# A change to a kernel

A Trainium2 kernel in raw Bass. Each change is traced through the code before it is run; then its result is given, and at the end why.

## The inputs

From the reference program:

~~~python
D_MODEL = 1024
BATCH = 1
SEQ = 512
DEPTH = 2
N_MIXERS = 2
N_MLA = (DEPTH + 1) // 2
N_HGRN = DEPTH // 2
MLA_HEADS = 8
MLA_Q_LORA = 512
MLA_KV_LORA = 256
MLA_NOPE = 128
MLA_ROPE = 64
MLA_V = 128
ROPE_BASE = 10000.0
ATTN_BLOCK = 128
HGRN_HEADS = 8
HGRN_DK = D_MODEL // HGRN_HEADS
HGRN_DV = D_MODEL // HGRN_HEADS
HGRN_CHUNK = 32
D_FF = 4 * D_MODEL
EPS = 1e-6
DEPTH_2 = 1
HEAD_DIM = 64
DSA_HEADS = 16
DSA_KV_DIM = 64
IDX_HEADS = 8
IDX_DIM = 32
DSA_TOPK = 256
NSA_HEADS = 16
NSA_KV_HEADS = 2
NSA_GROUP = NSA_HEADS // NSA_KV_HEADS
CMP_BLOCK = 32
CMP_STRIDE = 16
SEL_BLOCK = 64
SEL_TOPN = 4
WINDOW = 512
SSD_INNER = 2 * D_MODEL
SSD_HEAD_DIM = 64
SSD_HEADS = SSD_INNER // SSD_HEAD_DIM
SSD_GROUPS = 4
SSD_HPG = SSD_HEADS // SSD_GROUPS
SSD_STATE = 128
SSD_CONV_DIM = SSD_INNER + 2 * SSD_GROUPS * SSD_STATE
CONV_WIDTH = 4
SSD_CHUNK = 128
D_FF_2 = 4 * D_MODEL
Q_BLOCK = 128
NEG = -1e30
D_IN = sum(IN_SPLITS)
_drawn_inputs = setup_inputs
def setup_inputs(seed=0):
    out = dict(first_inputs(seed))
    for name, value in second_inputs(seed + 1).items():
        if name != "x":
            out[name + "_2"] = value
    return out
def setup_inputs(seed=0):
    import zlib
    import numpy as np
    out = dict(_drawn_inputs(seed))
    spreads = {}
    factors = {'hgrn_lb_logits': 8.0,
     'norm1_g_2': 6.174,
     'dsa_q_norm_2': 8.0,
     'dsa_k_norm_2': 8.0,
     'nsa_q_norm_2': 8.0,
     'nsa_k_norm_2': 8.0,
     'nsa_cmp_pos_2': 8.0,
     'ssd_conv_b_2': 8.0,
     'ssd_d_2': 8.0,
     'ssd_norm_g_2': 8.0,
     'norm2_g_2': 4.874}
    for name, (base, spread) in spreads.items():
        noise = np.random.default_rng([zlib.crc32(name.encode()), seed]).standard_normal(out[name].shape)
        drawn = base * np.exp(spread * noise) if base else spread * noise
        out[name] = jnp.asarray(drawn.astype(out[name].dtype))
    for name, factor in factors.items():
        out[name] = (out[name] * factor).astype(out[name].dtype)
    return out
~~~

## The kernel

This version passes the check below. Parts that the changes do not touch are left out, as marked.

~~~python
from contextlib import ExitStack
import numpy as np
import concourse.bass as bass
from concourse import mybir
P = 128
F32 = mybir.dt.float32
F32R = mybir.dt.float32r
I32 = mybir.dt.int32
ALU = mybir.AluOpType
ACT = mybir.ActivationFunctionType
AX_X = mybir.AxisListType.X
T = 512
D = 1024
NT = D // P
# ... lines 15 to 35 left out
COUNTS = [
    ("mla_in", 7), ("mla_rope", 2), ("mla_heads", 8), ("mla_o", 8),
    ("mlp0_up0", 16), ("mlp0_down0", 16), ("mlp0_up1", 16), ("mlp0_down1", 16),
    ("hgrn_heads", 32), ("hgrn_o", 8),
# ... lines 40 to 50 left out
SPLITS = [(0, FIRST["mla_rope"]), (FIRST["mla_o"], FIRST["nsa_cmp"]), (FIRST["nsa_out"], N_BLOCKS)]
# ... lines 52 to 67 left out
for _name, _n in [
    ("ident", 128), ("ones", 128), ("halves", 128), ("causal", 1280), ("tri", 128), ("chunks", 128),
# ... lines 70 to 74 left out
def tables():
# ... lines 76 to 80 left out
    put("ident", np.eye(P))
    put("ones", np.ones((P, P)))
    put("halves", (p[:, None] // 64 == p[None] // 64))
    causal = np.zeros((P, 1280), np.float32)
    for i in range(QT):
        k = np.arange(S_LEN[i])
        causal[:, CAUSAL_AT[i]:CAUSAL_AT[i] + S_LEN[i]] = np.where(k[None] <= (P * i + p)[:, None], 0.0, NEG)
    put("causal", causal)
# ... lines 89 to 104 left out
KINDS = ("squared", "summed", "total", "root", "inverse", "spread", "scaled", "added")
NORMS = {
    "norm_0": (8, 8, 1, 1, 1, 1, 8, 0), "q_lora": (4, 4, 1, 1, 1, 1, 4, 0), "kv_lora": (2, 2, 1, 1, 1, 1, 2, 0),
    "mla_o": (8, 10, 1, 1, 1, 1, 0, 8), "norm_1": (8, 8, 1, 1, 1, 1, 8, 0), "mlp0_down": (8, 8, 1, 1, 1, 1, 0, 8),
    "norm_2": (8, 8, 0, 1, 1, 1, 8, 0), "hgrn_o": (8, 10, 1, 1, 1, 1, 0, 8), "norm_3": (8, 8, 1, 1, 1, 1, 8, 0),
    "mlp1_down": (8, 8, 1, 1, 1, 1, 0, 8), "norm_4": (8, 8, 0, 1, 1, 1, 8, 0),
# ... lines 111 to 114 left out
class Memory:
    def __init__(self, nc, ctx):
# ... lines 117 to 125 left out
        self.ssum = sb("ssum", T)
# ... lines 127 to 148 left out
        self.ps = ctx.enter_context(nc.psum_tensor("ps", [P, 8 * T], F32))
    def sem(self, name):
        if name not in self.sem_of:
            self.sem_of[name] = self.new_sem(name)
        return self.sem_of[name]
    def past(self, name, kind):
        names = list(NORMS)
        return sum(NORMS[n][KINDS.index(kind)] for n in names[:names.index(name)])
    def norm_bank(self, name):
        return self.bank(6 if name.startswith("norm_") else 7)
    def bank(self, b, rows=slice(0, P)):
        return self.ps[rows, b * T:(b + 1) * T]
    def t(self, name, n, rows=slice(0, P), at=0):
        return self.tab[rows, TABS[name] + at:TABS[name] + at + n]
# ... lines 163 to 200 left out
def round_block(act, M, b, i=None, step=0, fresh=False):
    hi, _, slots = split_slot(M, b)
# ... lines 203 to 206 left out
def rest_block(dve, M, b, i=None, step=0):
    hi, lo, _ = split_slot(M, b)
    dve.wait_ge(M.sem("blocks_rounded"), (0 if i is None else i * step) + (splits_before(b) + 1))
    dve.tensor_tensor(lo, M.ring[:, b % RING, :], hi.bitcast(F32), ALU.subtract).then_inc(M.sem("blocks_split"), 1)
def wait_split(pe, M, b, i=None, step=0):
# ... lines 212 to 215 left out
def wait_block(pe, M, b, i=None, step=0):
    need = 16 * (b // RING + 1)
    pe.wait_ge(M.sem(f"weights_in{b % RING}"), need if i is None else i * (16 * step // RING) + need)
def gemm_pe(pe, M, name, tiles, per_tile, rhs, unroll, banks=4, looped=True, first_wait=None):
# ... lines 220 to 244 left out
def gemm_split_pe(pe, M, name, tiles, per_tile, hi, lo, unroll, banks=4, first_wait=None, looped=True, base=0,
                  done=0, between={}):
    used, free = M.sem("blocks_used"), M.sem(f"{name}_free")
    def tile(i, u, wait=None):
# ... lines 249 to 257 left out
                    between[u]()
                mm = split_matmul(pe, M, M.bank(base + u % banks), b, k, hi(kk), lo(kk),
                                  kk == 0, kk == per_tile * BLK - 1)
            mm.then_inc(used, 1)
    peeled = max([done] + [u + 1 for u in between])
    peeled = max(1, -(-peeled // unroll)) * unroll
    for u in range(done, peeled if looped else tiles):
        tile(None, u, first_wait if u == 0 else None)
    if looped:
        with pe.Fori(peeled // unroll, tiles // unroll) as i:
            for u in range(unroll):
                tile(i, u)
def gemm_out(eng, M, name, tiles, per_tile, unroll, banks, move, looped=True, given=False, ahead=None):
    used, free = M.sem("blocks_used"), M.sem(f"{name}_free")
    if not given:
        eng.drain().then_inc(free, banks)
    def tile(i, u):
        first = FIRST[name] + u * per_tile
        done = first + per_tile
        for blk in range(per_tile - 1):
            if ahead:
                ahead(first + blk, i, unroll * per_tile)
        eng.wait_ge(used, done if i is None else i * (unroll * per_tile) + done)
        move(u if i is None else i * unroll + u, u).then_inc(free, 1)
        if ahead:
            ahead(done - 1, i, unroll * per_tile)
    if looped:
        with eng.Fori(0, tiles // unroll) as i:
            for u in range(unroll):
                tile(i, u)
    else:
        for u in range(tiles):
            tile(None, u)
def gemm_ready(eng, M, name, tiles, banks):
    eng.wait_ge(M.sem(f"{name}_free"), banks + tiles)
def norm_act_root(act, M, name, dim):
    act.wait_ge(M.sem("norm_total"), 1 + M.past(name, "total"))
    act.activation(M.root[:, 0:QT], M.norm_bank(name)[:, 0:QT], ACT.Sqrt, bias=M.eps, scale=1.0 / dim)\
       .then_inc(M.sem("norm_root"), 1)
def norm_total_pe(pe, M, bank, src, first=True, last=True):
    for c in range(QT):
        mm = pe.matmul(bank[:, c:c + 1], src[:, c * P:(c + 1) * P], M.t("ones", 1),
                       start=(first and c == 0), stop=last, skip_group_check=True)
    return mm
def norm_spread_pe(pe, M, bank, columns):
# ... lines 303 to 308 stand in the diff
    norm_root_pe(pe, M, name)
def norm_root_pe(pe, M, name):
    pe.wait_ge(M.sem("norm_inverse"), 1 + M.past(name, "inverse"))
    norm_spread_pe(pe, M, M.norm_bank(name), lambda c: M.inv[:, c:c + 1].broadcast_to([P, P]))\
        .then_inc(M.sem("norm_spread"), 1)
def norm_dve_root(dve, M, name):
    dve.wait_ge(M.sem("norm_root"), 1 + M.past(name, "root"))
    dve.reciprocal(M.inv[:, 0:QT], M.root[:, 0:QT]).then_inc(M.sem("norm_inverse"), 1)
    dve.wait_ge(M.sem("norm_spread"), 1 + M.past(name, "spread"))
def scale_dve(dve, M, name, src, dst, gain, n):
    for k in range(n):
        dve.scalar_tensor_tensor(out=dst(k), in0=src(k), scalar=gain(k), in1=M.norm_bank(name),
                                 op0=ALU.mult, op1=ALU.mult).then_inc(M.sem("norm_scaled"), 1)
def add_norm_dve(dve, M, name, gain):
    for k in range(NT):
        dve.scalar_tensor_tensor(out=M.m[:, k, :], in0=M.m[:, k, :], scalar=gain(k),
                                 in1=M.norm_bank(name), op0=ALU.mult, op1=ALU.mult)
        dve.drain()
        dve.tensor_tensor(M.h[:, k, :], M.h[:, k, :], M.m[:, k, :], ALU.add)\
           .then_inc(M.sem("norm_added"), 1)
def att_scores_pe(pe, M, A, terms):
    for i in range(QT):
        for n, (q, k) in enumerate(terms):
            mm = pe.matmul(M.ps[:, S_AT[i]:S_AT[i] + S_LEN[i]], q[:, i * P:(i + 1) * P],
                           k[:, 0:S_LEN[i]], start=(n == 0), stop=(n == len(terms) - 1))
    mm.then_inc(M.sem(f"{A}_scores"), 1)
def att_mask_dve(dve, M, A, V, n, base, mask, scale):
    dve.wait_ge(M.sem(f"{A}_scores"), base + (n + 1))
    dve.memset(V.inv[:, n % 2, :], 0.0)
    for i in range(QT):
        s = V.p[n % 2][:, CAUSAL_AT[i]:CAUSAL_AT[i] + S_LEN[i]]
        dve.tensor_tensor_reduce(s, M.ps[:, S_AT[i]:S_AT[i] + S_LEN[i]], mask(i), scale, -3.0e38,
                                 ALU.add, ALU.max, V.top[:, n % 2, i:i + 1])
    dve.drain()
    dve.tensor_scalar(V.ntop[:, n % 2, :], V.top[:, n % 2, :], -1.0, None, ALU.mult)\
       .then_inc(M.sem(f"{A}_masked"), 1)
def att_exp_act(act, M, A, V, n, base):
    act.wait_ge(M.sem(f"{A}_masked"), base + (n + 1))
    for i in range(QT):
        s = V.p[n % 2][:, CAUSAL_AT[i]:CAUSAL_AT[i] + S_LEN[i]]
        e = act.activation(s, s, ACT.Exp, bias=V.ntop[:, n % 2, i:i + 1], scale=1.0,
                           accum_out=V.sum[:, n % 2, i:i + 1])
    e.then_inc(M.sem(f"{A}_exp"), 1)
def att_divide_dve(dve, M, A, V, n, base, gate=None):
    dve.wait_ge(M.sem(f"{A}_exp"), base + (n + 1))
# ... lines 354 to 362 left out
def att_turn_pe(pe, M, A, V, n, base):
    pe.wait_ge(M.sem(f"{A}_probs"), base + (n + 1))
    for k in range(QT):
        for i in range(k, QT):
            at = 3 * T + PT_AT[k] + (i - k) * P
            s = V.p[n % 2][:, CAUSAL_AT[i] + k * P:CAUSAL_AT[i] + (k + 1) * P]
            mm = pe.transpose(M.ps[:, at:at + P], s, M.t("ident", P))
# ... lines 370 to 375 left out
def att_out_pe(pe, M, A, V, n, base, values, bank, rows=slice(0, P)):
# ... lines 377 to 391 left out
def to_m_act(act, M, name, per_tile, unroll, banks, ahead=None):
    squared, summed = M.sem("norm_squared"), M.sem("norm_summed")
    def move(t, u):
        act.wait_ge(summed, t + (1 + M.past(name, "summed")))
        act.activation(M.sq[:, u % 2, :], M.bank(u % banks), ACT.Square).then_inc(squared, 1)
        return act.activation(tile_at(M.m, t), M.bank(u % banks), ACT.Copy)
    gemm_out(act, M, name, NT, per_tile, unroll, banks, move, looped=False, ahead=ahead)
    norm_act_root(act, M, name, D)
def to_m_dve(dve, M, name, ahead=None):
    squared, summed = M.sem("norm_squared"), M.sem("norm_summed")
    dve.memset(M.ssum[:, :], 0.0)
    dve.drain().then_inc(summed, 2)
    for t in range(NT):
        dve.wait_ge(squared, t + 1 + M.past(name, "squared"))
        dve.tensor_tensor(M.ssum[:, :], M.ssum[:, :], M.sq[:, t % 2, :], ALU.add)
        dve.drain().then_inc(summed, 1)
# ... lines 408 to 491 left out
def mla_pe(pe, M, R):
    def total(name, n):
        pe.wait_ge(M.sem("norm_summed"), n + M.past(name, "summed"))
        norm_total_pe(pe, M, M.norm_bank(name), M.ssum).then_inc(M.sem("norm_total"), 1)
    def first_total():
        pe.wait_ge(M.sem("inputs_in"), 16)
        total("norm_0", NT)
    mla_in_pe(pe, M, {(2, 4): first_total, (3, 4): lambda: norm_root_pe(pe, M, "norm_0"),
                      (5, 2): lambda: total("q_lora", 4), (6, 0): lambda: norm_root_pe(pe, M, "q_lora")})
    pe.wait_ge(M.sem("norm_scaled"), 4 + M.past("q_lora", "scaled"))
    pe.wait_ge(M.sem("mla_in_free"), 6)
    for pair in range(4):
        b, at = FIRST["mla_rope"] + pair // 2, 4 * (pair % 2)
        if pair % 2 == 0:
            wait_block(pe, M, b)
        for k in range(4):
            mm = pe.matmul(M.bank(ROPE_BANK[pair]), block_tile(M, b, at + k), R.proj[:, k, :],
                           start=(k == 0), stop=(k == 3))
        mm.then_inc(M.sem("blocks_used" if pair % 2 else "rope_pairs"), 1)
        if pair == 0:
            total("kv_lora", 2)
        if pair == 1:
            norm_root_pe(pe, M, "kv_lora")
    pe.wait_ge(M.sem("norm_scaled"), 2 + M.past("kv_lora", "scaled"))
    pe.wait_ge(M.sem("mla_in_free"), 7)
    def head(h):
        b = FIRST["mla_heads"] + h
        wait_block(pe, M, b)
        for k in range(4):
            pe.matmul(M.bank(0), block_tile(M, b, k), R.proj[:, k, :], start=(k == 0), stop=(k == 3))
        for k in range(2):
            pe.matmul(M.bank(1), block_tile(M, b, 4 + k), R.proj[:, 4 + k, :], start=(k == 0), stop=(k == 1))
        if h == 0:
            pe.wait_ge(M.sem("rope_read"), 2)
        for t in range(QT):
            for k in range(2):
                mm = pe.matmul(M.bank(2)[:, t * P:(t + 1) * P], R.proj[:, 4 + k, t * P:(t + 1) * P],
                               block_tile(M, b, 6 + k), start=(k == 0), stop=(k == 1))
        mm.then_inc(M.sem("blocks_used"), 1)
    def scores(h):
        pe.wait_ge(M.sem("mla_heads_free"), h + 1)
        if h == 0:
            pe.wait_ge(M.sem("rope_turned"), 5)
        half = slice(0, P)
        att_scores_pe(pe, M, "mla", [(R.q[:, h % 2, :], R.k[:, h % 2, :]),
                                     (R.qr[half, h // 2, :], R.krz[:, h % 2, :])])
    head(0)
    scores(0)
    for h in range(MLA_H):
        if h + 1 < MLA_H:
            pe.wait_ge(M.sem("mla_masked"), h + 1)
            head(h + 1)
        att_turn_pe(pe, M, "mla", R.att, h, 0)
        if h + 1 < MLA_H:
            scores(h + 1)
        if h:
            pe.wait_ge(M.sem("mla_y"), h)
# ... lines 549 to 555 stand in the diff
    act.wait_ge(M.sem("x_in"), 16)
    high = lambda k: act.activation(M.a_hi[:, k, :], M.h[:, k, :], ACT.Copy, scale=gain(k))\
        .then_inc(M.sem("tile_rounded"), 1)
    high(0)
    round_block(act, M, 0, fresh=True)
    for k in range(1, NT):
        high(k)
    round_block(act, M, 1, fresh=True)
    for k in range(NT):
        if k >= 2:
            act.wait_ge(M.sem("norm_summed"), k - 1 + M.past("norm_0", "summed"))
        act.activation(M.sq[:, k % 2, :], M.h[:, k, :], ACT.Square).then_inc(M.sem("norm_squared"), 1)
        if k in (2, 4):
            round_block(act, M, 1 + k // 2, fresh=True)
    round_block(act, M, 4)
    norm_act_root(act, M, "norm_0", D)
    for b in (5, 6):
        round_block(act, M, b)
    def square(name, n, first, dim):
        for k in range(n):
            act.wait_ge(M.sem("mla_in_free"), first + k + 1)
            if k >= 2:
                act.wait_ge(M.sem("norm_summed"), k - 1 + M.past(name, "summed"))
            act.activation(M.sq[:, k % 2, :], R.proj[:, first + k, :], ACT.Square).then_inc(M.sem("norm_squared"), 1)
        norm_act_root(act, M, name, dim)
    square("q_lora", 4, 0, 512)
    rope_tables_act(act, M, R)
    act.wait_ge(M.sem("mla_in_free"), 7)
    rope_swap_act(act, R, 0, R.proj[:, 6, :]).then_inc(M.sem("rope_read"), 1)
    square("kv_lora", 2, 4, 256)
    for pair in range(4):
        if pair % 2:
            act.wait_ge(M.sem("blocks_used"), FIRST["mla_rope"] + pair // 2 + 1)
        else:
            act.wait_ge(M.sem("rope_pairs"), pair // 2 + 1)
        if pair:
            act.wait_ge(M.sem("rope_turned"), pair)
        rope_swap_act(act, R, pair + 1, M.bank(ROPE_BANK[pair])).then_inc(M.sem("rope_read"), 1)
    def head(h):
        act.wait_ge(M.sem("blocks_used"), FIRST["mla_heads"] + h + 1)
        act.activation(R.q[:, h % 2, :], M.bank(0), ACT.Copy)
        act.activation(R.k[:, h % 2, :], M.bank(1), ACT.Copy)
        act.activation(R.v[:, h % 2, :], M.bank(2), ACT.Copy)
        act.drain().then_inc(M.sem("mla_heads_free"), 1)
    head(0)
    att_exp_act(act, M, "mla", R.att, 0, 0)
    for h in range(MLA_H):
# ... lines 603 to 609 left out
        for j in MLA_O_AT.get(h, ()):
            round_block(act, M, FIRST["mla_o"] + j, fresh=True)
    to_m_act(act, M, "mla_o", 1, 4, 4, round_ahead(act, M))
MLA_O_AT = {5: (0,), 6: (1,), 7: (2, 3)}
def mla_dve(dve, M, R):
# ... lines 615 to 635 left out
    dve.tensor_copy(R.scale, M.norm_bank("norm_0"))
# ... lines 637 to 641 left out
    def total(name, k):
        deferred_sum_dve(dve, M, name, k)
# ... lines 644 to 646 left out
    for t in range(4):
        project(t)
        if t:
            total("q_lora", t - 1)
    rest(6)
    total("q_lora", 3)
# ... lines 653 to 658 left out
    for k in range(2):
        total("kv_lora", k)
# ... lines 661 to 674 left out
    mask = lambda i: M.t("causal", S_LEN[i], at=CAUSAL_AT[i])
# ... lines 676 to 680 left out
    for h in range(MLA_H):
# ... lines 682 to 686 left out
        for j in MLA_O_AT.get(h, ()):
            rest(FIRST["mla_o"] + j)
    low_y(MLA_H - 1)
    to_m_dve(dve, M, "mla_o", rest_ahead(dve, M))
    add_norm_deferred_dve(dve, M, "mla_o", lambda k: M.c("gains", 8 + k), "norm_1", lambda k: M.c("gains", 16 + k))
# ... lines 692 to 701 left out
def deferred_tile_act(act, M, norm, k, gain):
    act.activation(M.a_hi[:, k, :], M.h[:, k, :], ACT.Copy, scale=gain(k)).then_inc(M.sem("tile_rounded"), 1)
    if k >= 2:
        act.wait_ge(M.sem("norm_summed"), k - 1 + M.past(norm, "summed"))
# ... lines 706 to 711 left out
def deferred_sum_dve(dve, M, norm, k):
    dve.wait_ge(M.sem("norm_squared"), k + 1 + M.past(norm, "squared"))
    if k == 0:
        dve.tensor_copy(M.ssum[:, :], M.sq[:, 0, :])
    else:
        dve.tensor_tensor(M.ssum[:, :], M.ssum[:, :], M.sq[:, k % 2, :], ALU.add)
    dve.drain().then_inc(M.sem("norm_summed"), 1)
def add_norm_deferred_dve(dve, M, branch, gain_m, norm, gain):
    for k in range(NT + 1):
        if k < NT:
            dve.scalar_tensor_tensor(out=M.m[:, k, :], in0=M.m[:, k, :], scalar=gain_m(k),
                                     in1=M.norm_bank(branch), op0=ALU.mult, op1=ALU.mult)
# ... lines 724 to 729 left out
def norm_total_once_pe(pe, M, norm):
    pe.wait_ge(M.sem("norm_summed"), NT + M.past(norm, "summed"))
    norm_total_pe(pe, M, M.norm_bank(norm), M.ssum).then_inc(M.sem("norm_total"), 1)
def split_norm_dve(dve, M, name, src, gain, hi, lo, before=None):
    def scale(k):
        if before:
            before(k)
        dve.scalar_tensor_tensor(out=M.sq[:, k % 2, :], in0=src(k), scalar=gain(k), in1=M.norm_bank(name),
# ... lines 738 to 752 left out
def split_input_dve(dve, M, name, gain, lo, before=None):
# ... lines 754 to 772 left out
def mlp_pe(pe, M, name, norm, a_lo):
    total = lambda: norm_total_once_pe(pe, M, norm)
    spread = lambda: norm_root_pe(pe, M, norm)
    for part in range(2):
        hi, lo = lambda k: M.a_hi[:, k, :], lambda k: a_lo[:, k, :]
        if part == 0 and name != "ff":
            first_tiles_pe(pe, M, f"{name}_up0", norm, a_lo)
            total()
            gemm_split_pe(pe, M, f"{name}_up0", HALF, 1, hi, lo, 4, done=4, between={4: spread})
        elif part == 0:
            gemm_split_pe(pe, M, f"{name}_up0", HALF, 1, hi, lo, 4, first_wait=wait_scaled(pe, M, norm),
                          between={1: total, 2: spread})
# ... lines 785 to 793 left out
def hidden_act(act, M, name, part, root=None):
# ... lines 795 to 808 left out
def hidden_dve(dve, M, name, part, norm, root=False):
    first = FIRST[f"{name}_up{part}"]
    def tile(i, u):
        dve.wait_ge(M.sem(f"{name}_up{part}_free"), u + 5 if i is None else i * 4 + (u + 5))
        t = u if i is None else i * 4 + u
        dve.tensor_tensor(M.ssum[:, :], M.sq[:, u % 2, :], M.norm_bank(norm), ALU.mult)
        dve.drain()
        dve.tensor_tensor(M.ssum[:, :], M.ssum[:, :], M.ssum[:, :], ALU.mult)
        dve.drain()
        split_dve(dve, M.ssum[:, :], tile_at(M.hid_hi, t), tile_at(M.hid_lo, t)).then_inc(M.sem(f"{name}_hidden"), 1)
# ... lines 819 to 872 left out
def mlp_dve(dve, M, name, gain, norm):
# ... lines 874 to 880 left out
    dve.memset(M.ssum[:, :], 0.0)
    dve.drain()
    def add(i, u):
# ... lines 884 to 888 left out
        dve.tensor_tensor(M.ssum[:, :], M.ssum[:, :], M.sq[:, u % 2, :], ALU.add)
        dve.drain().then_inc(M.sem("norm_summed"), 1)
# ... lines 891 to 925 left out
    t = [R.tmp[:, n, :] for n in range(5)]
    dve.tensor_tensor(t[0], l0, l1, ALU.max)
    dve.drain()
    dve.tensor_tensor(t[1], l0, t[0], ALU.subtract)
    dve.tensor_tensor(t[2], l1, t[0], ALU.subtract)
    dve.drain().then_inc(M.sem("small_ready"), 1)
    dve.wait_ge(M.sem("small_done"), 2)
    dve.tensor_tensor(t[3], t[1], t[2], ALU.add)
    dve.drain()
    dve.reciprocal(t[4], t[3])
    dve.drain()
    dve.tensor_tensor(t[1], t[1], t[4], ALU.mult)
    dve.tensor_tensor(t[2], t[2], t[4], ALU.mult)
    dve.drain()
    dve.tensor_tensor(t[2], t[2], t[1], ALU.add)
    dve.drain()
    dve.tensor_tensor(R.lb, t[2], t[1], ALU.subtract)
    dve.drain()
    dve.tensor_scalar(R.one_lb, R.lb, -1.0, 1.0, ALU.mult, ALU.add)
    dve.memset(R.kz, 0.0)
    dve.memset(R.masked, 0.0)
    dve.drain()
def hgrn_pe(pe, M, R):
    used = M.sem("blocks_used")
    readers = ["hg_banks_free", "hg_banks_free", "hg_v", "hg_gate_free"]
    def project(j, i, ahead, between=None):
        b = FIRST["hgrn_heads"] + 4 * ahead + j
        pe.wait_ge(M.sem("blocks_split"), i * 4 + (splits_before(b) + 1))
        if ahead:
            pe.wait_ge(M.sem(readers[j]), i + 1)
        for k in range(BLK):
            if j == 0 and not ahead:
                wait_scaled(pe, M, "norm_2")(k)
            if k == 4 and between:
                between()
            mm = split_matmul(pe, M, M.bank(j), b, k, M.a_hi[:, k, :], M.a_lo[:, k, :], k == 0, k == 7)
        mm.then_inc(used, 1)
    def turn_values(i, ahead):
        pe.wait_ge(M.sem("hg_vt"), i + (ahead + 1))
        for t in range(QT):
            s = slice(t * P, (t + 1) * P)
            mm = pe.transpose(M.bank(2)[:, s], R.vt[:, s], M.t("ident", P))
        mm.then_inc(M.sem("hg_v_turned"), 1)
    def states(tt, bank):
        for r in range(4):
# ... lines 971 to 979 stand in the diff
            .then_inc(M.sem("hg_spread"), 1)
    def head(i, nxt, prev):
        if nxt:
            project(0, i, 1, (lambda: total(i - 1)) if prev else None)
            project(1, i, 1, (lambda: spread(i - 1)) if prev else None)
        elif prev:
            total(i - 1)
            spread(i - 1)
        pe.wait_ge(M.sem("hg_rel"), i + 1)
        if prev:
            pe.wait_ge(M.sem("hg_y"), i)
        for t in range(QT):
            s = slice(t * P, (t + 1) * P)
            mm = pe.matmul(M.bank(4)[:, s], R.k_rel[:, s], R.q_rel[:, s], start=True, stop=True)
        mm.then_inc(M.sem("hg_pairs"), 1)
        pe.wait_ge(M.sem("hg_dec"), i + 1)
        for t in range(QT):
            s = slice(t * P, (t + 1) * P)
            mm = pe.transpose(M.bank(5)[:, s], R.k_dec[:, s], M.t("ident", P))
# ... lines 999 to 1004 stand in the diff
        states(1, 5)
        def last_states():
            pe.wait_ge(M.sem("hg_chained"), i * 4 + 1)
            states(2, 6)
            pe.wait_ge(M.sem("hg_chained"), i * 4 + 2)
            states(3, 5)
        if nxt:
            project(3, i, 1, last_states)
# ... lines 1013 to 1018 stand in the diff
            s = slice(t * P, (t + 1) * P)
            pe.matmul(M.bank(4)[:, s], R.v[:, s], R.masked[:, s], start=(t == 0), stop=False,
                      skip_group_check=True)
            for r in range(4):
                c = 4 * t + r
                w = slice(c * CH, (c + 1) * CH)
                mm = pe.matmul(M.bank(4)[:, w], R.state[:, c, :], R.q_dec[:, w], start=False, stop=(c == N_CH - 1),
                               skip_group_check=True)
        mm.then_inc(M.sem("hg_out"), 1)
    for j in range(4):
        project(j, 0, 0)
    turn_values(0, 0)
    head(0, True, False)
# ... lines 1032 to 1042 stand in the diff
        act.wait_ge(M.sem("blocks_used"), i * 4 + (FIRST["hgrn_heads"] + 4 * ahead + 3))
        act.activation(R.vt, M.bank(2), ACT.Copy).then_inc(M.sem("hg_vt"), 1)
    def values(i, ahead):
        act.wait_ge(M.sem("hg_v_turned"), i + (ahead + 1))
        act.activation(R.v, M.bank(2), ACT.Copy).then_inc(M.sem("hg_v"), 1)
    def round_next(i, ahead, j):
        b = FIRST["hgrn_heads"] + 4 * (ahead + 1) + j
        round_block(act, M, b, None if isinstance(i, int) else i, 4)
    def front(i, ahead):
        act.wait_ge(M.sem("blocks_used"), i * 4 + (FIRST["hgrn_heads"] + 4 * (ahead + 1)))
        act.activation(R.f, M.bank(1), ACT.Sigmoid).then_inc(M.sem("hg_sig"), 1)
        act.activation(R.sq, M.bank(0), ACT.Sigmoid).then_inc(M.sem("hg_sig"), 1)
        act.activation(R.sg, M.bank(3), ACT.Sigmoid).then_inc(M.sem("hg_sig"), 1)
        if not ahead:
            values(i, 0)
            for j in range(3):
                round_next(i, 0, j)
        act.wait_ge(M.sem("hg_f"), i + (ahead + 1))
        act.activation(R.logf, R.f, ACT.Ln).then_inc(M.sem("hg_logf"), 1)
        round_next(i, ahead, 3)
        act.wait_ge(M.sem("hg_diffs"), i + (ahead + 1))
        act.activation(R.e_ref, R.d_ref, ACT.Exp).then_inc(M.sem("hg_exp"), 1)
        act.activation(R.e_neg, R.d_ref, ACT.Exp, scale=-1.0).then_inc(M.sem("hg_exp"), 1)
        act.activation(R.e_last, R.d_last, ACT.Exp).then_inc(M.sem("hg_exp"), 1)
        act.activation(R.e_b, R.b, ACT.Exp).then_inc(M.sem("hg_exp"), 1)
    def body(i, nxt):
        act.wait_ge(M.sem("hg_keys_turned"), i + 1)
        for r in range(4):
            rows = slice(32 * r, 32 * r + 32)
            act.activation(R.kz[rows, r, :], M.bank(5, rows), ACT.Copy)
        act.drain().then_inc(M.sem("hg_keys_kept"), 1)
        if nxt:
            round_next(i, 1, 0)
            round_next(i, 1, 1)
            keep_values(i, 1)
            round_next(i, 1, 2)
            front(i, 1)
        act.wait_ge(M.sem("hg_out"), i + 1)
        act.activation(M.sq[:, 0, :], M.bank(4), ACT.Square).then_inc(M.sem("hg_squared"), 1)
        if nxt:
            values(i, 1)
        act.wait_ge(M.sem("hg_total"), i + 1)
        act.activation(M.root[:, 0:QT], M.bank(7)[:, 0:QT], ACT.Sqrt, bias=M.eps, scale=1.0 / P)\
           .then_inc(M.sem("hg_root"), 1)
    keep_values(0, 0)
# ... lines 1088 to 1091 left out
    to_m_act(act, M, "hgrn_o", 1, 4, 4, round_ahead(act, M))
def hgrn_dve(dve, M, R):
# ... lines 1094 to 1102 left out
        dve.wait_ge(M.sem("hg_sig"), i * 3 + (3 * ahead + 1))
# ... lines 1104 to 1106 left out
        dve.wait_ge(M.sem("hg_sig"), i * 3 + (3 * ahead + 3))
# ... lines 1108 to 1171 left out
    to_m_dve(dve, M, "hgrn_o", rest_ahead(dve, M))
    add_norm_deferred_dve(dve, M, "hgrn_o", lambda k: M.c("gains", 40 + k), "norm_3",
# ... lines 1174 to 1177 left out
def head_norms_pe(pe, M, name, n):
    for k in range(n):
# ... lines 1180 to 1183 left out
        mm.then_inc(M.sem("norm_summed"), 1)
# ... lines 1185 to 1192 left out
def head_norms_act(act, M, name, srcs):
    for k, src in enumerate(srcs):
        if k >= 2:
            act.wait_ge(M.sem("norm_summed"), k - 1 + M.past(name, "summed"))
        act.activation(M.sq[:, k % 2, :], src, ACT.Square).then_inc(M.sem("norm_squared"), 1)
    n = len(srcs)
    act.wait_ge(M.sem("norm_summed"), n + M.past(name, "summed"))
# ... lines 1200 to 1222 left out
class Pairs:
    def __init__(self, M, name, unroll, q, view, staged, kinds, y, before, more=None):
# ... lines 1225 to 1230 left out
        self.before = before
# ... lines 1232 to 1258 left out
    def pe(self, pe, M, extra=None):
# ... lines 1260 to 1275 left out
        def turn(i, n, half):
            pe.wait_ge(M.sem(f"{A}_probs"), i * (2 * per) + (2 * n + half + 1))
            for piece, tiles in enumerate(PIECES):
# ... lines 1279 to 1281 left out
                for k in tiles:
                    for t in range(k, QT):
                        at = (PIECE_BANK + c % 2) * T + PIECE_AT[k][1] + (t - k) * P
                        s = V.p[2 * (n % 2) + half][:, CAUSAL_AT[t] + k * P:CAUSAL_AT[t] + (k + 1) * P]
                        mm = pe.transpose(M.ps[:, at:at + P], s, M.t("ident", P))
                mm.then_inc(M.sem(f"{A}_turned"), 1)
        def out(i, n):
# ... lines 1289 to 1291 left out
            first, last = kind == 0, kind == len(self.kinds) - 1
# ... lines 1293 to 1299 left out
            for k in (0, 1, 3, 2):
                piece, at = PIECE_AT[k]
                for half in range(2):
                    mm = pe.matmul(M.ps[HALVES[half], PAIR_OUT * T + k * P:(PAIR_OUT + 1) * T],
                                   values[:, k * P + 64 * half:k * P + 64 * half + 64],
                                   V.pt[n % 2][half][piece][:, at:at + PT_LEN[k]],
                                   start=(first and k == 0), stop=(last and k == 2), skip_group_check=True)
# ... lines 1307 to 1356 left out
    def dve(self, dve, M, gate=None):
# ... lines 1358 to 1421 left out
def branch_out_dve(dve, M, name, per_tile, unroll, before, first=False, last=False):
    dve.drain().then_inc(M.sem(f"{name}_free"), 2)
    before()
    with dve.Fori(0, NT // unroll) as i:
        for u in range(unroll):
# ... lines 1427 to 1434 left out
            else:
                dve.tensor_tensor(M.ssum[:, :], M.bank(2 * (u % 2) + 1), M.sq[:, u % 2, :], ALU.mult)
                dve.drain()
                dve.tensor_tensor(m, m, M.ssum[:, :], ALU.add)
            dve.drain().then_inc(M.sem(f"{name}_free"), 1)
            rest_block(dve, M, FIRST[name] + u * (1 + per_tile) + per_tile + 2, i, unroll * (1 + per_tile))
            if last:
# ... lines 1442 to 1449 left out
class Dsa:
    def __init__(self, M):
# ... lines 1452 to 1461 left out
        for _ in range(4):
# ... lines 1463 to 1466 left out
        last, at = M.carve(at, T)
        self.view = PairView(p, [[pt(15), pt(18)], [pt(21), [b[:, 2, :], b[:, 3, :], last]]], small)
# ... lines 1469 to 1474 left out
def dsa_pe(pe, M, R):
# ... lines 1476 to 1488 left out
    for n, src in enumerate((R.value_t, R.proj[:, 5, :])):
        for t in range(QT):
            mm = pe.transpose(M.bank(2 + n)[:, t * P:(t + 1) * P], src[:, t * P:(t + 1) * P], M.t("ident", P))
# ... lines 1492 to 1542 left out
def dsa_ready_dve(dve, M, R):
    dve.memset(R.ikz, 0.0)
    dve.tensor_copy(R.mask[:, 0:P], M.t("causal", P))
    dve.drain().then_inc(M.sem("zeroed"), 1)
def dsa_dve(dve, M, R):
# ... lines 1548 to 1551 left out
    for i in range(1, QT):
        s = R.mask[:, CAUSAL_AT[i]:CAUSAL_AT[i] + S_LEN[i]]
        for h in range(IDX_H):
            dve.wait_ge(M.sem("dsa_relu"), n + 1)
            dve.scalar_tensor_tensor(out=s, in0=R.relu[:, n % 2, 0:S_LEN[i]], scalar=R.iw[:, i, h:h + 1],
                                     in1=s if h else M.t("causal", S_LEN[i], at=CAUSAL_AT[i]),
# ... lines 1558 to 1576 left out
def dsa_pool(pool, M, R):
    rows = M.residual.rearrange("(k p) t -> p k t", p=P)
    for n in range(2):
        tiles = slice(4 * n, 4 * n + 4)
        pool.wait_ge(M.sem("norm_added"), 4 * n + 4 + M.past("mlp1_down", "added"))
# ... lines 1582 to 1587 left out
class Nsa:
    def __init__(self, M):
# ... lines 1590 to 1608 left out
        self.view = PairView([p0, p1, more[:, 0:1280], more[:, 1280:2560]],
                             [[[pt[:, 0:512], pt[:, 512:1024], pt[:, 1024:1280]], [b[:, 3, :], b[:, 5, :], b[:, 6, :]]],
                              [[M.sq[:, 0, :], M.sq[:, 1, :], M.ssum],
# ... lines 1612 to 1627 left out
        self.pairs = Pairs(M, "nsa", 2, self.q, self.view, self.staged,
                           [(self.ks, self.val_s, lambda half: self.masks[:, half, :]),
                            (self.kw, self.val_w, lambda half: M.t("causal", 1280))], self.y, PAIRS, self.stage_pt)
# ... lines 1631 to 1635 left out
def nsa_pe(pe, M, R):
# ... lines 1637 to 1649 left out
    for n, src in enumerate((R.vs, R.vw, R.ng)):
        for t in range(QT):
            mm = pe.transpose(M.bank(n)[:, t * P:(t + 1) * P], src[:, t * P:(t + 1) * P], M.t("ident", P))
    mm.then_inc(M.sem("turned_in"), 1)
    pe.wait_ge(M.sem("small_kept"), 2)
    pe.transpose(M.bank(3)[:, 0:P], R.vcmp.rearrange("p a b -> p (a b)"), M.t("ident", P))\
# ... lines 1656 to 1666 left out
    for n in range(4):
# ... lines 1668 to 1670 left out
        for j in range(4):
            mm = pe.transpose(M.bank(4 + n % 2)[:, j * P:(j + 1) * P], R.p[:, n, j * P:(j + 1) * P], M.t("ident", P))
# ... lines 1673 to 1719 left out
def nsa_dve(dve, M, R):
# ... lines 1721 to 1767 left out
        dve.tensor_reduce(R.part, p.rearrange("p (j x) -> p x j", j=4), AX_X, ALU.add)
        dve.drain()
        part = R.part.rearrange("p (i n) -> p i n", n=32)
        dve.tensor_tensor(z, z, part, ALU.add)
        g = R.gates[:, 8 * half + 4 * quad:8 * half + 4 * quad + 4, :].rearrange("p j i -> p (j i)")
        dve.tensor_tensor(rows16(p), rows16(p), wide(g), ALU.mult)
        dve.drain().then_inc(M.sem("nsa_cmp_gated"), 1)
    dve.tensor_reduce(R.imp, R.z[:, :, 0:32].rearrange("p g (j m) -> p g j m", m=4), AX_X, ALU.add)
    dve.drain()
    dve.tensor_tensor(R.imp, R.imp, R.z[:, :, 4:36:4], ALU.add)
    dve.drain()
    bias = M.t("sel_bias", 32).rearrange("p (i j) -> p i j", j=SEL_N)
    for g in range(2):
        dve.tensor_tensor(R.imp[:, 4 * g:4 * g + 4, :], R.imp[:, 4 * g:4 * g + 4, :], bias, ALU.add)
    dve.drain()
    for r in range(8):
        own = R.imp[:, r, :].unsqueeze(2).broadcast_to([P, 8, 8])
        other = R.imp[:, r, :].unsqueeze(1).broadcast_to([P, 8, 8])
        square = lambda x: x.rearrange("p (a b) -> p a b", b=8)
        dve.tensor_tensor(square(R.gt[:, r, :]), other, own, ALU.is_gt)
        dve.tensor_tensor(square(R.eq[:, r, :]), other, own, ALU.is_equal)
    dve.drain()
    dve.tensor_tensor(R.eq, R.eq, M.t("before", 64).unsqueeze(1).broadcast_to([P, 8, 64]), ALU.mult)
    dve.drain()
    dve.tensor_tensor(R.gt, R.gt, R.eq, ALU.add)
    dve.drain()
    dve.tensor_reduce(R.rank, R.gt.rearrange("p r (j a) -> p (r j) a", a=8), AX_X, ALU.add)
    dve.drain()
    dve.tensor_scalar(R.rank, R.rank, 3.5, NEG, ALU.is_gt, ALU.mult)
    dve.drain()
    for g in range(2):
        for i in range(QT):
            n = 2 * (i + 1)
            sel = R.rank[:, (4 * g + i) * 8:(4 * g + i) * 8 + n].unsqueeze(2).broadcast_to([P, n, 64])
            blocks = lambda x: x.rearrange("p (b k) -> p b k", k=64)
            dve.tensor_tensor(blocks(R.masks[:, g, CAUSAL_AT[i]:CAUSAL_AT[i] + S_LEN[i]]),
                              blocks(M.t("causal", S_LEN[i], at=CAUSAL_AT[i])), sel, ALU.add)
    dve.drain()
    def gate(i, u, half, kind):
        at = i * 2 + (16 * (kind + 1) + 8 * half + u)
        return tile_at(R.gates, at)
    R.pairs.dve(dve, M, gate)
    branch_out_dve(dve, M, "nsa_out", 1, 2, lambda: split_y_dve(dve, M, "nsa", R.y))
def input_norm_pe(pe, M, name):
    for k in range(NT):
# ... lines 1813 to 1819 stand in the diff
    for k in range(NT):
        if after:
            act.wait_ge(M.sem("norm_added"), k + 1 + M.past(after, "added"))
        if k >= 2:
            act.wait_ge(M.sem("norm_summed"), k - 1 + M.past(name, "summed"))
        act.activation(M.sq[:, k % 2, :], M.h[:, k, :], ACT.Square).then_inc(M.sem("norm_squared"), 1)
    if fill:
        fill()
    act.wait_ge(M.sem("norm_summed"), NT + M.past(name, "summed"))
    act.activation(M.root[:, 0:QT], M.norm_bank(name)[:, 0:QT], ACT.Sqrt, bias=M.eps, scale=1.0 / D)\
       .then_inc(M.sem("norm_root"), 1)
STEPS = 10
N_STATE = QT - 1
class Ssd:
    def __init__(self, M):
        tiles = [M.big[:, n, :] for n in range(16)]
        at = 0
        for _ in range(21):
            t, at = M.carve(at, T)
            tiles.append(t)
        take = lambda n: [tiles.pop(0) for _ in range(n)]
        self.conv = [take(6), take(6)]
        self.gate = [take(4), take(4)]
        self.x_tok = take(4)
        self.b_tok, self.cb = take(2)
        self.decay = take(2)
        self.c_dec = take(2)
        self.state = [None] + take(3)
        self.xw = self.decay + self.c_dec[0:1]
        small = take(4)
        self.sig = [M.sq[:, 0, :], M.sq[:, 1, :]]
        self.acum, self.dt = small[0:2]
        self.acol = small[2][:, 0:128].rearrange("p (c h) -> p c h", c=QT)
        self.dtc = small[2][:, 128:256].rearrange("p (c h) -> p c h", c=QT)
        self.to_end = small[2][:, 256:384].rearrange("p (c h) -> p c h", c=QT)
        self.chunk_decay = small[2][:, 384:512].rearrange("p (c h) -> p c h", c=QT)
        self.a = small[3][:, 0:2]
        self.y = M.big[:, 16:32, :]
def ssd_block(g, s):
    return FIRST["ssd_in"] + 1 + STEPS * g + s
def head_cols(x, e):
    return x[:, e * 64:(e + 1) * 64]
def ssd_pe(pe, M, R):
    used = M.sem("blocks_used")
    ones_row = lambda k: M.t("ident", 1, at=k).broadcast_to([P, P])
# ... lines 1865 to 1872 left out
    def turn(g):
# ... lines 1874 to 1877 left out
        for c in range(QT):
            s = slice(c * P, (c + 1) * P)
            mm = pe.transpose(M.bank(2)[:, s], cv[4][:, s], M.t("ident", P))
        mm.then_inc(M.sem("ssd_b_turned"), 1)
        for c in range(QT):
            s = slice(c * P, (c + 1) * P)
            for k in range(4):
                mm = pe.transpose(M.bank(3 + c)[:, k * P:(k + 1) * P], cv[k][:, s], M.t("ident", P))
# ... lines 1886 to 1912 left out
        bank = 6 if pair % 2 == 0 else 3
# ... lines 1914 to 1927 left out
    for n, src in enumerate((R.acum, R.dt)):
        for c in range(QT):
            mm = pe.transpose(M.bank(2 + n)[:, c * P:(c + 1) * P], src[:, c * P:(c + 1) * P], M.t("ident", P))
# ... lines 1931 to 1952 left out
    norm_pe(pe, M, "ssd_norm", 16)
    branch_out_pe(pe, M, "ssd_out", M.hid_lo, M.hid_hi, 2, 4,
                  lambda blk: pe.wait_ge(M.sem("norm_scaled"), BLK * (blk + 1) + M.past("ssd_norm", "scaled")))
def ssd_act(act, M, R):
# ... lines 1957 to 1980 left out
    def squares(s):
        for k in ssd_squares(s):
            act.wait_ge(M.sem("ssd_y"), k + 1)
            if k >= 2:
                act.wait_ge(M.sem("norm_summed"), k - 1 + M.past("ssd_norm", "summed"))
# ... lines 1986 to 2023 left out
def ssd_dve(dve, M, R):
# ... lines 2025 to 2090 left out
    def sums(s):
        for k in ssd_squares(s):
            dve.wait_ge(M.sem("norm_squared"), k + 1 + M.past("ssd_norm", "squared"))
            if k == 0:
                dve.tensor_copy(M.ssum[:, :], M.sq[:, 0, :])
            else:
                dve.tensor_tensor(M.ssum[:, :], M.ssum[:, :], M.sq[:, k % 2, :], ALU.add)
            dve.drain().then_inc(M.sem("norm_summed"), 1)
# ... lines 2099 to 2168 left out
    branch_out_dve(dve, M, "ssd_out", 2, 4, scale, last=True)
# ... lines 2170 to 2202 left out
def to_h_dve(dve, M, name, per_tile, unroll, banks, looped=True, ahead=None, base=0, given=False):
# ... lines 2204 to 2206 left out
    gemm_out(dve, M, name, NT, per_tile, unroll, banks, move, looped=looped, ahead=ahead, given=given)
# ... lines 2208 to 2253 left out
        deferred_low_dve(dve, M, "norm_5", k, gain)
    deferred_sum_dve(dve, M, "norm_5", NT - 1)
    for k in range(1, RING):
        rest_block(dve, M, FIRST["ff_up0"] + k)
    dve.drain().then_inc(M.sem("ff_down0_free"), 2)
    hidden_dve(dve, M, "ff", 0, "norm_5")
    to_h_dve(dve, M, "ff_down0", 2, 2, 2, ahead=rest_ahead(dve, M), base=DOWN, given=True)
    dve.drain().then_inc(M.sem("ff_down1_free"), 2)
    hidden_dve(dve, M, "ff", 1, "norm_5")
    def ahead(b, i, step):
        if b + RING < N_BLOCKS:
            rest_block(dve, M, b + RING)
    to_h_dve(dve, M, "ff_down1", 2, 2, 2, looped=False, ahead=ahead, base=DOWN, given=True)
def program(nc, wall, cols, tabs, pos, x, out, residual):
    with ExitStack() as ctx:
        M = Memory(nc, ctx)
        M.residual = residual
        M.eps = EPS
        mla = Mla(M)
        hgrn = Hgrn(M)
        dsa = Dsa(M)
        nsa = Nsa(M)
        ssd = Ssd(M)
        block = ctx.enter_context(nc.Block())
        @block.sync
        def _(sp):
            sp.dma_start(mla.pos, pos.partition_broadcast(P).rearrange("p a t -> p (a t)"))\
              .then_inc(M.sem("columns_in"), 16)
            sp.dma_start(M.col[:, :], cols).then_inc(M.sem("columns_in"), 16)
            sp.dma_start(M.h[:, :, :], x.rearrange("(k p) t -> p k t", p=P)).then_inc(M.sem("x_in"), 16)
            stream_weights(sp, M, wall, N_BLOCKS, lambda: sp.dma_start(M.tab[:, :], tabs).then_inc(M.sem("inputs_in"), 16))
        @block.gpsimd
        def _(pool):
            pool.wait_ge(M.sem("inputs_in"), 16)
            dsa_pool(pool, M, dsa)
            pool.wait_ge(M.sem("nsa_cmp_kept"), 4)
            pairs_pool(pool, M, nsa.pairs, "nsa_norm", 11)
            ssd_pool(pool, M, ssd)
            pool.wait_ge(M.sem("blocks_used"), FIRST["mix_out"] - 2)
            pool.dma_start(M.h[:, :, :], residual.rearrange("(k p) t -> p k t", p=P))\
                .then_inc(M.sem("residual_in"), 16)
            pool.wait_ge(M.sem("ff_down1_free"), NT + 2)
            pool.dma_start(out.rearrange("(k p) t -> p k t", p=P), M.h[:, :, :]).then_inc(M.sem("out_done"), 16)
            pool.wait_ge(M.sem("out_done"), 16)
        @block.tensor
# ... lines 2299 to 2309 stand in the diff
            ssd_pe(pe, M, ssd)
            tail_pe(pe, M)
        @block.scalar
        def _(act):
            mla_act(act, M, mla)
            mlp_act(act, M, "mlp0", "norm_1", "mla_o", lambda k: M.c("gains", 16 + k))
            input_norm_act(act, M, "norm_2", "mlp0_down")
            split_input_act(act, M, "norm_2")
            hgrn_act(act, M, hgrn)
            mlp_act(act, M, "mlp1", "norm_3", "hgrn_o", lambda k: M.c("gains", 48 + k))
            input_norm_act(act, M, "norm_4", "mlp1_down")
            dsa_act(act, M, dsa)
            nsa_act(act, M, nsa)
            ssd_act(act, M, ssd)
            tail_act(act, M)
        @block.vector
        def _(dve):
            mla_dve(dve, M, mla)
            mlp_dve(dve, M, "mlp0", lambda k: M.c("gains", 24 + k), "norm_1")
            norm_dve_root(dve, M, "norm_2")
            split_input_dve(dve, M, "norm_2", lambda k: M.c("gains", 32 + k), M.a_lo)
            hgrn_dve(dve, M, hgrn)
            mlp_dve(dve, M, "mlp1", lambda k: M.c("gains", 56 + k), "norm_3")
            dsa_ready_dve(dve, M, dsa)
            norm_dve_root(dve, M, "norm_4")
            split_input_dve(dve, M, "norm_4", lambda k: M.c("norm1", k), M.a2_lo,
                            lambda k: dve.wait_ge(M.sem(f"residual_out{k // 4}"), 16))
            dsa_dve(dve, M, dsa)
            nsa_dve(dve, M, nsa)
            ssd_dve(dve, M, ssd)
            tail_dve(dve, M)
def pack(w, n_order=None, k_first=False):
    K, N = w.shape
    t = w.reshape(K // P, P, N // P, P).transpose(2, 0, 1, 3)
    return t.reshape(-1, P, P)
def lay_weights(v):
    wall = np.zeros((N_BLOCKS, P, BLK * P), np.float32)
    def put(name, tiles):
        n = dict(COUNTS)[name]
        tiles = np.asarray(tiles)
        full = np.zeros((n * BLK, P, P), np.float32)
        full[:len(tiles)] = tiles
        wall[FIRST[name]:FIRST[name] + n] = full.reshape(n, BLK, P, P).transpose(0, 2, 1, 3).reshape(n, P, BLK * P)
    def put_mlp(name, up, down):
        up, down = pack(up).reshape(2, -1, P, P), pack(down).reshape(NT, 2, -1, P, P)
# ... lines 2355 to 2366 left out
    put("mla_o", pack(v["mla_w_o"][0]))
# ... lines 2368 to 2371 left out
    put("hgrn_o", pack(v["hgrn_w_o"][0]))
# ... lines 2373 to 2388 left out
    both = np.zeros((32, 2, P, P), np.float32)
# ... lines 2390 to 2453 left out
~~~

## The check

Each version is built for the chip and then run in the instruction-level simulator with its race detector on. The run must end, and the outputs must be finite and agree with the reference within bounds. A version can fail by a data race, a semaphore race, a deadlock, NaN or inf, wrong values, a read of memory that it has not written, or a refusal by the build. The simulator fills memory that was never written with NaN and refuses most reads of bytes that still belong to an earlier tile. The race detector takes semaphore waits and drains, with what follows from them, as order. Queue order serves between TensorE's matmuls and transposes, except in the row-tile case below; on another engine it does not order a compute instruction's write after an earlier compute instruction's read, whatever the distance. It also counts as data races, when nothing orders them, two engines on one PSUM bank and 32-partition quadrant, reads included; two matmuls from different row tiles of one tiling mode into one bank and quadrant; and two Pool instructions in which different Q7 cores both read or both write the same 16 partitions, the cores being counted from each operand's start partition. A wait on an engine's compute instruction covers its earlier compute instructions. Most reads of SBUF or PSUM bytes last written under another tensor's name are refused, padding included.

## Change 1, to the kernel above

~~~diff
--- before.py
+++ after.py
@@ -303,6 +303,15 @@
     for c in range(QT):
         mm = pe.matmul(bank[:, c * P:(c + 1) * P], columns(c), M.t("ident", P), start=True, stop=True)
     return mm
+def idle_pe(pe, M, bank, n):
+    for _ in range(n):
+        pe.matmul(M.bank(bank)[:, 0:256], M.t("ident", P), M.t("causal", 256), start=True, stop=True)
+def branch_norm_pe(pe, M, name, n, bank):
+    idle_pe(pe, M, bank, 3)
+    pe.wait_ge(M.sem("norm_summed"), n + M.past(name, "summed"))
+    norm_total_pe(pe, M, M.norm_bank(name), M.ssum).then_inc(M.sem("norm_total"), 1)
+    idle_pe(pe, M, bank, 2)
+    norm_root_pe(pe, M, name)
 def norm_pe(pe, M, name, n):
     pe.wait_ge(M.sem("norm_summed"), n + M.past(name, "summed"))
     norm_total_pe(pe, M, M.norm_bank(name), M.ssum).then_inc(M.sem("norm_total"), 1)
@@ -549,7 +558,8 @@
         att_out_pe(pe, M, "mla", R.att, h, 0, lambda k: R.v[:, h % 2, k * P:(k + 1) * P], 6)
     gemm_split_pe(pe, M, "mla_o", NT, 1, lambda k: M.a_hi[:, k, :], lambda k: M.a_lo[:, k, :], 4,
                   first_wait=lambda k: pe.wait_ge(M.sem("mla_y"), k + 1))
-    norm_pe(pe, M, "mla_o", NT + 2)
+    branch_norm_pe(pe, M, "mla_o", NT + 2, 4)
+    idle_pe(pe, M, 4, 7)
 def mla_act(act, M, R):
     gain = lambda k: M.c("gains", k)
     act.wait_ge(M.sem("columns_in"), 32)
@@ -971,9 +981,13 @@
             mm = pe.matmul(M.bank(bank)[:, r * P:(r + 1) * P], R.kz[:, r, tt * P:(tt + 1) * P],
                            R.v[:, tt * P:(tt + 1) * P], start=True, stop=True)
         mm.then_inc(M.sem("hg_chunk_states"), 1)
-    def total(i):
+    def total(i, last=False):
+        if last:
+            idle_pe(pe, M, 0, 8)
         pe.wait_ge(M.sem("hg_squared"), i + 1)
         norm_total_pe(pe, M, M.bank(7), M.sq[:, 0, :]).then_inc(M.sem("hg_total"), 1)
+        if last:
+            idle_pe(pe, M, 0, 2)
     def spread(i):
         pe.wait_ge(M.sem("hg_inverse"), i + 1)
         norm_spread_pe(pe, M, M.bank(7), lambda c: M.inv[:, c:c + 1].broadcast_to([P, P]))\
@@ -999,6 +1013,8 @@
         mm.then_inc(M.sem("hg_keys_turned"), 1)
         if nxt:
             project(2, i, 1)
+        else:
+            idle_pe(pe, M, 0, 5)
         pe.wait_ge(M.sem("hg_v"), i + 1)
         pe.wait_ge(M.sem("hg_keys_kept"), i + 1)
         states(0, 6)
@@ -1013,6 +1029,7 @@
             turn_values(i, 1)
         else:
             last_states()
+            idle_pe(pe, M, 0, 4)
         pe.wait_ge(M.sem("hg_chained"), i * 4 + 4)
         pe.wait_ge(M.sem("hg_pairs_masked"), i + 1)
         for t in range(QT):
@@ -1032,11 +1049,13 @@
     with pe.Fori(1, MLA_H - 1) as i:
         head(i, True, True)
     head(7, False, True)
-    total(7)
+    total(7, True)
     spread(7)
+    idle_pe(pe, M, 0, 7)
     pe.wait_ge(M.sem("hg_y_split"), 8)
     gemm_split_pe(pe, M, "hgrn_o", NT, 1, lambda k: R.y_hi[:, k, :], lambda k: R.y_lo[:, k, :], 4)
-    norm_pe(pe, M, "hgrn_o", NT + 2)
+    branch_norm_pe(pe, M, "hgrn_o", NT + 2, 4)
+    idle_pe(pe, M, 4, 7)
 def hgrn_act(act, M, R):
     hgrn_bounds_act(act, M, R)
     def keep_values(i, ahead):
@@ -1813,7 +1832,9 @@
         pe.wait_ge(M.sem("norm_squared"), k + 1 + M.past(name, "squared"))
         mm = norm_total_pe(pe, M, M.norm_bank(name), M.sq[:, k % 2, :], first=(k == 0), last=(k == NT - 1))
         mm.then_inc(M.sem("norm_summed"), 1)
+        idle_pe(pe, M, 0, 1)
     norm_root_pe(pe, M, name)
+    idle_pe(pe, M, 0, 5)
 def wait_scaled(pe, M, name):
     return lambda k: pe.wait_ge(M.sem("norm_scaled"), k + 1 + M.past(name, "scaled"))
 def input_norm_act(act, M, name, after, fill=None):
@@ -2299,11 +2320,13 @@
         def _(pe):
             mla_pe(pe, M, mla)
             mlp_pe(pe, M, "mlp0", "norm_1", M.a_lo)
-            norm_pe(pe, M, "mlp0_down", NT)
+            branch_norm_pe(pe, M, "mlp0_down", NT, 0)
+            idle_pe(pe, M, 0, 5)
             input_norm_pe(pe, M, "norm_2")
             hgrn_pe(pe, M, hgrn)
             mlp_pe(pe, M, "mlp1", "norm_3", M.a_lo)
-            norm_pe(pe, M, "mlp1_down", NT)
+            branch_norm_pe(pe, M, "mlp1_down", NT, 0)
+            idle_pe(pe, M, 0, 5)
             input_norm_pe(pe, M, "norm_4")
             dsa_pe(pe, M, dsa)
             nsa_pe(pe, M, nsa)
~~~

### Trace

1. Hunks in order.
 - Helpers: `idle_pe` issues n fp32 matmuls into columns 0:256 of a given bank from `ident` and `causal`; `branch_norm_pe` is `norm_pe` with three idles before the `norm_summed` wait and two after the total.
 - MLA tail: `norm_pe` becomes `branch_norm_pe(..., 4)`, then seven idles in bank 4.
 - `total(i, last=False)`: for `last`, eight idles in bank 0 before the wait and two after.
 - `head`, not `nxt`: five idles in bank 0 after the key transposes.
 - `head`, not `nxt`: four more after `last_states()`.
 - HGRN tail: `total(7, True)`, seven idles in bank 0, `branch_norm_pe(..., 4)`, seven idles in bank 4.
 - `input_norm_pe`: one idle in bank 0 per tile, five at the end.
 - `program`: both MLP down norms use bank 0, then five idles.
 No semaphore is added and no wait removed.

2. Is the new matmul legal and are its operands written? `M.t("ident", P)` is [128,128] and `M.t("causal", 256)` is [128,256]. The output is 256 fp32 columns, 1024 of 2048 bytes, inside one bank. Operands and output start at partition 0. `first_total` runs `pe.wait_ge(M.sem("inputs_in"), 16)` early in MLA, ahead of every idle, and PE issues later work behind it. `tables()` fills `ident` with an eye and `causal` with 0 or `NEG`. The product is the causal table, whose lowest value, -1e30, is finite. Neither operand is a value any printed line rewrites.

3. Semaphore counts. `idle_pe` carries no `then_inc`. In `branch_norm_pe` the total still increments `norm_total` once and `norm_root_pe` increments `norm_spread` once. In `input_norm_pe`, `mm.then_inc(M.sem("norm_summed"), 1)` precedes the idle, so the increment stays on the real total. The `NORMS` counts hold. `total(i - 1)` inside the Fori uses the default `last=False`; `head(7, False, True)` is the only call with `nxt` false, so the two `else` branches run once each.

4. MLA, bank 4. Does another engine read bank 4 when the first three idles run ahead of `norm_summed`? `gemm_split_pe(..., "mla_o", ..., 4, ...)` uses `banks=4`, base 0, so ACT reads banks 0 to 3 in `to_m_act`. The norm is in bank 7 (`norm_bank` gives 7 for names not starting with `norm_`). Bank 4 was earlier a landing place of `att_turn_pe` (`3 * T + PT_AT`). The gemm's `first_wait` takes `mla_y` up to 8 at k=7; head 7's y comes from the attention output, which uses the transposed probabilities after they were copied out. The copy-out lines are left out, but the y values consume its result. Masking of the last scores precedes `mla_probs`. So nothing reads bank 4 any longer.

5. Seven idles in bank 4 after the spread: DVE then reads bank 7 in `add_norm_deferred_dve`, ACT has finished banks 0 to 3 or reads bank 7 for the root. None is bank 4. The next MLP's use of bank 4 comes later on the same PE queue; the Trainium skill's tensor-engine page says matmuls start and complete in program order.

6. Head 7, five idles in bank 0. Bank 0 received head 7's q projection from `project(0, 6, 1)`. Readers: ACT `act.activation(R.sq, M.bank(0), ACT.Sigmoid)`, and DVE forming q. Before the idles PE has passed `hg_rel` >= 8 and `hg_dec` >= 8. `R.q_rel` for head 7 cannot exist before bank 0 was turned into q, and DVE takes the sigmoids through `hg_sig`, so ACT's read is behind it too. Could DVE reread bank 0 for `q_dec` after `hg_rel`? The DVE lines are left out. The design frees banks 0 and 1 together by `hg_banks_free`, which `project(0, i, 1)` awaits before `hg_rel` of the same head is awaited, so the free is not meant to depend on late work. The printed lines show no later reader.

7. Four idles after `last_states()` and ten in `total(7, True)`: bank 0 again. In those intervals PE's real work is in banks 4, 5, 6 and 7; ACT reads bank 4 (`Square`) and bank 7 (`Sqrt`). `front` for a next head does not run. The start flag in `idle_pe` clears bits only in bank 0: the Trainium skill's PSUM page puts the zero region at the one 2 KiB bank. The open accumulation in bank 4 (`start=(t == 0)`, then `start=False`) is untouched.

8. HGRN output. The seven idles in bank 0 precede the gemm; its tile 0 begins with `kk == 0` as start, so the -1e30 residue is overwritten over all 512 columns. Then `branch_norm_pe(..., 4)`: bank 4 held head 7's output. ACT's Square of it is covered by `hg_squared` >= 8, and DVE's y by `hg_y_split` >= 8, both awaited before the gemm. The gemm itself uses banks 0 to 3. The last seven idles in bank 4 have no reader.

9. MLP down norms, bank 0. The first three idles run before `norm_summed`, when down tiles may still be being read. Which banks are those? The `mlp_pe` down calls and the value of `DOWN` are left out. In the printed tail, `dve.drain().then_inc(M.sem("ff_down0_free"), 2)` is given before `hidden_dve` even reads the up tiles, with `base=DOWN` and two banks, so down banks are apart from up's four (base 0). `hidden_dve` waits `u + 5`, which fits four up banks. If the two MLPs follow that layout, bank 0 is an up bank, and every up read in bank 0 precedes the hidden tiles that each down tile contracts over. The call choosing 0 here, and 4 after gemms in banks 0 to 3, agrees with this. If instead these downs were based at 0, this would collide with the last reads; no printed line shows that.

10. `input_norm_pe`: totals accumulate in bank 6 with `start` only at k=0; the idle between k and k+1 starts in bank 0, so bank 6 bits survive. ACT squares come from SBUF `M.h`, and the scaling reads bank 6. HGRN and DSA write bank 0 later from PE. Nothing waits on an idle, so each idle only adds finite PE time and no cycle forms.

11. Weighing: no semaphore, SBUF tile or real accumulation changes; the added writes are scratch. The riskiest are the three unguarded idles in bank 0 before `mlp0_down`'s wait; the closing evidence is `base=DOWN` with the early `ff_down0_free` grant, which separates down from up. Next is bank 0 in head 7, closed by the wait `pe.wait_ge(M.sem("hg_rel"), i + 1)`. The forecast is that the version passes, with a PSUM race the remaining possibility.

Verdict before the run: it passes the check (chance of passing: 86 in 100).

### Result

The version passed the check. It also gave the right result on a Trainium2 chip.

## Why change 1 passed

A near version failed with a data race:

~~~text
PsumBankConflict: PSUM bank conflict (core 0): PE WRITE(ps) and the earlier DVE READ(ps) both use PSUM bank 0, partitions 0-31, and nothing orders them: the earlier instruction is DVE instruction #778 and engine PE is only synchronized with DVE instructions through #774.
Prior Instruction I-14400 : DVE TensorTensor wait:S[hg_sig]>=R[DVE_tmp_14397] out=[dt.float32@big_50_set:[[16384, 128], [1, 512]]] in=[dt.float32@big_50_set:[[16384, 128], [1, 512]], dt.float32@ps_set:[[4096, 128], [1, 512]]] op=AluOpType.mult 
[cut]
~~~

From that version to this one:

~~~diff
--- before.py
+++ after.py
@@ -998,7 +998,6 @@
             project(1, i, 1, (lambda: spread(i - 1)) if prev else None)
         elif prev:
-            total(i - 1, True)
+            total(i - 1)
             spread(i - 1)
-            idle_pe(pe, M, 0, 3)
         pe.wait_ge(M.sem("hg_rel"), i + 1)
         if prev:
~~~

The idles added in head 7 write bank 0, which still holds head 7's query projection, written by `project(0, i, 1)` when `i` is 6 and read by ACT (`act.activation(R.sq, M.bank(0), ACT.Sigmoid)`) and by DVE. The first idles of head 7, `idle_pe(pe, M, 0, 5)`, stand after `pe.wait_ge(M.sem("hg_rel"), i + 1)`, which is 8 there. The pair matmuls between that wait and the idles read `R.q_rel`, which is made from that projection, so the wait likely follows the DVE read; the DVE lines that increment `hg_rel` are left out.

The near version called `total(i - 1, True)` and `idle_pe(pe, M, 0, 3)` in the `elif prev` branch, before that wait. `total` with `last` true issues eight idles in bank 0 at once. The message names DVE #778, a TensorTensor multiply waiting on `hg_sig` and reading bank 0 of `ps`, with PE synchronized only through #774. Which idle collided is not named; likely the first of the eight.

Here that branch calls `total(i - 1)` with no idles, and `total(7, True)` comes only after `head(7, False, True)`, past the wait.

The deciding rule is the check's and the message's: two engines on one bank and quadrant need order. The Trainium skill's PSUM page says the chip does not arbitrate a collision but raises an error. The near version on a chip: not run.

The trace in hindsight. The forecast was right. Step 6 decided it: PE has passed `hg_rel` >= 8 before the first idles of head 7, which is the protection the near version lacked.

One clause of step 9 is wrong: it has `hidden_dve` read the up tiles, but its printed lines read `M.sq` and the norm bank, so the up banks must be emptied elsewhere, likely in the left-out lines of `hidden_act`. The conclusion of the step does not depend on it. 

Step 6 rested on left-out DVE lines; the message confirms a DVE read of bank 0 behind `hg_sig`, and the pass settles that no unordered later read was found by the check. Step 9 guessed the MLP down layout from `base=DOWN` in the tail, and step 4 inferred from left-out copy lines; the pass shows that the check found no conflict at either place, while the layout itself stays unprinted. Step 11 ranked bank 0 before the `mlp0_down` wait as riskiest, with head 7 second; the near version's run shows head 7 to be a real edge.

To carry over. When filler matmuls write a scratch PSUM bank, find the last reader of that bank on every other engine and check that the PE queue has already passed a wait that follows the read, at each call site, since moving the filler ahead of one wait can expose it.
